# A change to a kernel

A Trainium2 kernel in Tile for eight cores. Each change is traced through the code before it is run; then its result is given, and at the end why.

## The inputs

From the reference program:

~~~python
D_MODEL = 1024
BATCH = 1
SEQ = 256
DEPTH = 4
N_MIXERS = 3
D_FF = 2816
CONV_WIDTH = 3
POOL_WINDOWS = (2, 4, 8, 16)
POOL_GROUPS = len(POOL_WINDOWS)
POOL_CH = D_MODEL // POOL_GROUPS
HEAD_DIM = 64
N_HEADS = D_MODEL // HEAD_DIM
N_KV_HEADS = 2
GQA_GROUP = N_HEADS // N_KV_HEADS
WINDOW = 128
BLOCK = 128
NUM_BUCKETS = 32
MAX_EXACT = NUM_BUCKETS // 2
MAX_DISTANCE = 128
EPS = 1e-6
N_A = (DEPTH + 2) // 3
N_B = (DEPTH + 1) // 3
N_C = DEPTH // 3
kernel_name = "interleaved_hybrid_conv_pool_swa_macaron"
_drawn_inputs = setup_float32
def setup_float32(seed: int = 0) -> dict:
    key = jax.random.key(0)
    ks = iter(jax.random.split(key, 32))
    def nrm(shape, scale):
        return jax.random.normal(next(ks), shape, jnp.float32) * scale
    def gain(shape):
        return 1.0 + nrm(shape, 0.1)
    qkv_w = (N_HEADS + 2 * N_KV_HEADS) * HEAD_DIM
    return {
        "x": nrm((BATCH, SEQ, D_MODEL), 1.0),
        "ffn1_norm": gain((DEPTH, D_MODEL)),
        "ffn1_w_in": nrm((DEPTH, D_MODEL, 2 * D_FF), D_MODEL ** -0.5),
        "ffn1_w_out": nrm((DEPTH, D_FF, D_MODEL), D_FF ** -0.5),
        "mix_norm": gain((DEPTH, D_MODEL)),
        "ffn2_norm": gain((DEPTH, D_MODEL)),
        "ffn2_w_in": nrm((DEPTH, D_MODEL, 2 * D_FF), D_MODEL ** -0.5),
        "ffn2_w_out": nrm((DEPTH, D_FF, D_MODEL), D_FF ** -0.5),
        "conv_w_in": nrm((N_A, D_MODEL, 3 * D_MODEL), D_MODEL ** -0.5),
        "conv_w": nrm((N_A, CONV_WIDTH, D_MODEL), CONV_WIDTH ** -0.5),
        "conv_w_out": nrm((N_A, D_MODEL, D_MODEL), D_MODEL ** -0.5),
        "pool_w": nrm((N_B, POOL_GROUPS, POOL_CH, POOL_CH), POOL_CH ** -0.5),
        "pool_b": nrm((N_B, D_MODEL), 0.02),
        "pool_scale": 0.5 + nrm((N_B, D_MODEL), 0.05),
        "attn_w_qkv": nrm((N_C, D_MODEL, qkv_w), D_MODEL ** -0.5),
        "attn_b_qkv": nrm((N_C, qkv_w), 0.02),
        "attn_q_norm": gain((N_C, HEAD_DIM)),
        "attn_k_norm": gain((N_C, HEAD_DIM)),
        "attn_sinks": nrm((N_C, N_HEADS), 0.5),
        "attn_w_o": nrm((N_C, N_HEADS * HEAD_DIM, D_MODEL), (N_HEADS * HEAD_DIM) ** -0.5),
        "attn_b_o": nrm((N_C, D_MODEL), 0.02),
        "rel_bias": nrm((NUM_BUCKETS, N_HEADS), 0.5),
    }
def setup_float32(seed=0):
    import zlib
    import numpy as np
    out = dict(_drawn_inputs(seed))
    spreads = {}
    factors = {'pool_b': 5.934,
     'attn_b_qkv': 3.533,
     'attn_q_norm': 3.162,
     'attn_k_norm': 3.825,
     'attn_sinks': 25.051,
     'attn_b_o': 3.751}
    for name, (base, spread) in spreads.items():
        noise = np.random.default_rng([zlib.crc32(name.encode()), seed]).standard_normal(out[name].shape)
        drawn = base * np.exp(spread * noise) if base else spread * noise
        out[name] = __import__('jax').numpy.asarray(drawn.astype(out[name].dtype))
    for name, factor in factors.items():
        out[name] = (out[name] * factor).astype(out[name].dtype)
    return out
def setup_inputs():
    return {k: jnp.asarray(v).astype(jnp.bfloat16) for k, v in setup_float32(0).items()}
~~~

## The kernel

This version passes the check below. Parts that the changes do not touch are left out, as marked.

~~~python
import math
import numpy as np
from concourse import bass, mybir
BF = mybir.dt.bfloat16
F32 = mybir.dt.float32
AF = mybir.ActivationFunctionType
ALU = mybir.AluOpType
CORES = ("core_a", "core_b", "hbm")
NT = 128
FS = 352
EPS = 1e-6
NWB = 5
SDT = F32
WINS = (2, 4, 8, 16)
def input_shard_spec():
    return {
        "x": (None, None, CORES),
        "ffn1_norm": (None, CORES),
        "mix_norm": (None, CORES),
        "ffn2_norm": (None, CORES),
        "ffn1_w_out": (None, CORES, None),
        "ffn2_w_out": (None, CORES, None),
        "conv_w": (None, None, CORES),
# ... lines 24 to 37 left out
def _tables():
    ident = np.eye(128, dtype=np.float32)
    t = np.arange(128)
    bands = np.zeros((4, 128, 3, 128), np.float32)
    for g, w in enumerate(WINS):
        src, dst = t[:, None], t[None, :]
        own = ((src <= dst) & (src > dst - w)).astype(np.float32)
        prev = (src - 128 > dst - w).astype(np.float32)
        cnt = np.minimum(t + 1, w).astype(np.float32)[None, :]
        bands[g, :, 0] = own / cnt - ident
        bands[g, :, 1] = own / w - ident
        bands[g, :, 2] = prev / w
    d = np.arange(384) - 127
    ok = (d >= 0) & (d < 128)
    onehot = np.zeros((32, 384), np.float32)
    b = _buckets(np.clip(d, 0, 127))
# ... lines 54 to 59 stand in the diff
    G = [list(range(8))]
    ident_np, bands_np, onehot_np, mask_np = _tables()
    ident_d = nc.inline_tensor(ident_np, name="t_ident")
# ... lines 63 to 69 stand in the diff
        wpool = st.enter_context(tc.sbuf_pool(name="wts", bufs=1))
        xpool = st.enter_context(tc.sbuf_pool(name="xch", bufs=1))
        apool = st.enter_context(tc.sbuf_pool(name="act", bufs=2))
# ... lines 73 to 91 stand in the diff
        nc.vector.memset(negh[:], -0.5)
        ones8 = cpool.tile([8, 1], F32, name="ones8")
        nc.vector.memset(ones8[:], 1.0 / 1024.0)
# ... lines 95 to 122 stand in the diff
            wo = wpool.tile([128, 8, 128], BF, name=f"cwo{j}")
            for b in (1, 2, 0):
                for k in range(0, 8, 2):
                    nc.sync.dma_start(
                        out=wi[:, b, k:k + 2],
                        in_=ins["conv_w_in"][j, k * 128:(k + 2) * 128, bass.ds(pid * 128 + b * 1024, 128)].rearrange("(k p) c -> p k c", p=128))
            for k in range(0, 8, 2):
                nc.sync.dma_start(out=wo[:, k:k + 2], in_=ins["conv_w_out"][j, k * 128:(k + 2) * 128].rearrange("(k p) c -> p k c", p=128))
            conv_w[j] = (wi, wo)
        P, A = {}, {}
        def raw(name, shape, src, eng=None):
            b = cpool.tile(shape, BF, name=name + "_b")
            (eng or nc.sync).dma_start(out=b[:], in_=src)
# ... lines 136 to 144 stand in the diff
            A["sink_b"] = raw("sink", [128, 2], ins["attn_sinks"][:, :].to_broadcast([128, 2]))
            A["rb_b"] = raw("rb", [32, 2], ins["rel_bias"][:, :])
            gq_b = cpool.tile([128, 2], BF, name="gq_b")
            for h in range(2):
                nc.sync.dma_start(out=gq_b[h * 64:h * 64 + 64, 0:1], in_=ins["attn_q_norm"].rearrange("o p -> p o"))
                nc.sync.dma_start(out=gq_b[h * 64:h * 64 + 64, 1:2], in_=ins["attn_k_norm"].rearrange("o p -> p o"))
            A["gq_b"] = gq_b
            bqkv = ins["attn_b_qkv"]
            ba_b = cpool.tile([128, 256], BF, name="ba_b")
            nc.sync.dma_start(out=ba_b[:, 0:128], in_=bqkv[:, bass.ds(pid * 128, 128)].to_broadcast([128, 128]))
            nc.sync.dma_start(out=ba_b[:, 128:192], in_=bqkv[:, bass.ds(kof + 1024, 64)].to_broadcast([128, 64]))
            nc.sync.dma_start(out=ba_b[:, 192:256], in_=bqkv[:, bass.ds(kof + 1152, 64)].to_broadcast([128, 64]))
            A["ba_b"] = ba_b
            oh_f = cpool.tile([32, 384], F32, name="oh_f")
            nc.sync.dma_start(out=oh_f[:], in_=onehot_d[:, :])
            mk = cpool.tile([2, 384], F32, name="mk")
            nc.sync.dma_start(out=mk[:], in_=mask_d[:, :])
            A["oh_f"], A["mk"] = oh_f, mk
            band = cpool.tile([128, 3, 128], F32, name="band")
            nc.sync.dma_start(out=band[:], in_=bands_d[bass.ds(pid // 2, 1)].rearrange("o p k c -> p (o k) c"))
            A["band"] = band
        def load_pool():
            P["w"] = wpool.tile([128, 2, 128], BF, name="plw")
            nc.sync.dma_start(out=P["w"][:], in_=ins["pool_w"][0, 0].rearrange("(k p) c -> p k c", p=128))
        def load_attn():
            wqkv = ins["attn_w_qkv"]
            kof = pid // 4 * 64
            wa = wpool.tile([128, 8, 256], BF, name="awqkv")
            wo = wpool.tile([128, 8, 128], BF, name="awo")
            for k in range(0, 8, 2):
                ks = slice(k * 128, k * 128 + 256)
                nc.sync.dma_start(out=wa[:, k:k + 2, 0:128], in_=wqkv[0, ks, bass.ds(pid * 128, 128)].rearrange("(k p) c -> p k c", p=128))
                nc.sync.dma_start(out=wa[:, k:k + 2, 128:192], in_=wqkv[0, ks, bass.ds(kof + 1024, 64)].rearrange("(k p) c -> p k c", p=128))
                nc.sync.dma_start(out=wa[:, k:k + 2, 192:256], in_=wqkv[0, ks, bass.ds(kof + 1152, 64)].rearrange("(k p) c -> p k c", p=128))
            for k in range(0, 8, 2):
                nc.sync.dma_start(out=wo[:, k:k + 2], in_=ins["attn_w_o"][0, k * 128:k * 128 + 256].rearrange("(k p) c -> p k c", p=128))
            A.update(wa=wa, wo=wo)
            A["kT"] = cpool.tile([128, 2, 128], SDT, name="kT")
            A["v"] = cpool.tile([128, 2, 64], BF, name="vtok")
        def f32copy(name, b):
# ... lines 185 to 210 stand in the diff
            bias = cpool.tile([128, 2, 256], F32, name="bias")
            nc.vector.tensor_copy(bias[:], A["brev"][:, :, ::-1])
            A["bias"] = bias
        ev = [[xpool.tile([128, 8, NT], BF, name=f"ev{s}{b}") for b in range(2)] for s in range(2)]
        rv = [[xpool.tile([128, 8, NT], BF, name=f"rv{s}{b}") for b in range(2)] for s in range(2)]
        ssv = [[xpool.tile([8, NT], F32, name=f"ssv{s}{b}") for b in range(2)] for s in range(2)]
        fin = [xpool.tile([128, 8, NT], BF, name=f"fin{s}") for s in range(2)]
        shared = [t[:] for l in ev + rv + ssv for t in l] + [t[:] for t in fin]
        bufs = {"ev": ev, "rv": rv, "ss": ssv}
        cnt = {}
        def nxt(kind, s):
# ... lines 222 to 240 stand in the diff
        zbuf = {}
        pidv = nc.vector.partition_id()
        with tc.collective(replica_groups=G, shared_outs=shared, sems=80) as cc, \
                tc.manual_schedule(engines={mybir.EngineType.PE, mybir.EngineType.DVE, mybir.EngineType.Activation, mybir.EngineType.Pool}):
            semi = iter(cc.sems)
            def bcast(dst, src, **kw):
                sem = next(semi)
                inc = cc.remote_dma_broadcast_einops(dst, src, remote_sem=sem, **kw)
                cc.wait_inc(sem, inc, acquire=[dst])
            def pow_half(o, i):
                e = negh[:, :1] if o.shape[1] == 1 else negh[:, :1].to_broadcast([128, o.shape[1]])
                nc.gpsimd.tensor_tensor(o, i, e, ALU.pow)
            def gather(s, t):
# ... lines 254 to 282 stand in the diff
                nc.tensor.matmul(mp[:], sslot[s][:], ones8[:], start=True, stop=True)
                t = apool.tile([128, 1], F32, name="rm", tag="rm")
                nc.vector.tensor_copy(t[:], mp[:])
# ... lines 286 to 292 stand in the diff
                def up(c):
                    w = 128 if c < 2 else 96
                    gp = psum.tile([128, 2, 128], F32, name="gp", tag="gu", bufs=3)
                    for k in range(8):
                        nc.tensor.matmul(gp[:, :, :w], h[s][:, k, :], win[:, k, :, c * 128:c * 128 + w], start=k == 0, stop=k == 7)
                    gps.append(gp)
                def act(c):
                    w = 128 if c < 2 else 96
                    r, gp = rcol[s], gps[c]
                    sg = apool.tile([128, 128], F32, name="sg", tag="sg", bufs=4)
                    nc.scalar.activation(sg[:, :w], gp[:, 0, :w], AF.Silu, scale=r[:])
                    gg = apool.tile([128, 128], BF, name="g", tag="g", bufs=4)
                    nc.vector.scalar_tensor_tensor(gg[:, :w], gp[:, 1, :w], r[:], sg[:, :w], ALU.mult, ALU.mult)
                    gs.append(gg)
                def down(c):
# ... lines 308 to 341 stand in the diff
                    for k in range(8):
                        nc.tensor.matmul(zp[:], half[:], dst[:, k, :], start=False, stop=k == 7)
                    xo = apool.tile([128, NT], BF, name="xo", tag="yb")
# ... lines 345 to 359 stand in the diff
                    nc.tensor.matmul(zp[:], w[:, k, :], h[s][:, k, :], start=k == 0, stop=k == 7)
                return zp
            def conv(s, j, g, gn):
                wi, wo = conv_w[j]
                cw = A["cw"]
                if s == 0:
                    zb = cpool.tile([128, 2 + 2 * NT], F32, name=f"zb{j}")
                    nc.vector.memset(zb[:, 0:2], 0.0)
                    zbuf[j] = zb
                zb = zbuf[j]
                cp = psum.tile([128, 3, NT], F32, name="cp", tag="gu", bufs=3)
                def mm(b):
                    for k in range(8):
# ... lines 373 to 407 stand in the diff
                up = psum.tile([128, NT], F32, name="utp", tag="gu", bufs=3)
# ... lines 409 to 418 stand in the diff
                    nc.tensor.matmul(zp[:], u[:], band[:, 0, :], start=True, stop=True)
# ... lines 420 to 432 stand in the diff
                qk = psum.tile([128, 256], F32, name="qk", tag="gu", bufs=3)
# ... lines 434 to 499 stand in the diff
                        nc.tensor.matmul(op[hh * 64:hh * 64 + 64, :], A["v"][:, kb, :], pts[:, hh * nk + kb, :], start=kb == 0, stop=kb == nk - 1)
# ... lines 501 to 515 stand in the diff
                tp = psum.tile([128, NT], BF, name="xt", tag="tr", bufs=1)
                nc.tensor.transpose(tp[:], xin[s][:], ident[:])
                xs = apool.tile([128, NT], BF, name="xs", tag="xs", bufs=4)
                nc.vector.tensor_scalar(xs[:], tp[:], gcol(0, 0), None, ALU.mult)
                gather(s, xs[:])
                xn = apool.tile([128, NT], F32, name="xn", tag=f"xn{s}", bufs=2)
                nc.vector.tensor_copy(xn[:], tp[:])
# ... lines 523 to 545 stand in the diff
                        yield from conv(s, i // 3, gcol(i, 2), gn)
                    elif i == 1:
                        hooks((i, "pool", s))
                        yield from poolmix(s, gcol(i, 2), gn)
# ... lines 550 to 567 stand in the diff
~~~

## The check

Each version is built for the chip and then run in the instruction-level simulator with its race detector on. The run must end, and the outputs must be finite and agree with the reference within bounds. A version can fail by a data race, a semaphore race, a deadlock, NaN or inf, wrong values, a read of memory that it has not written, or a refusal by the build. The simulator fills memory that was never written with NaN and refuses most reads of bytes that still belong to an earlier tile. Tile gives a tile its slot at its first write; tiles of one tag take their slots in the order in which the code first writes them, while other ready work may be reordered; a deadlock over slots is found when the kernel is built.

## Change 1, to the kernel above

~~~diff
--- before.py
+++ after.py
@@ -54,6 +54,58 @@
     onehot[b[ok], np.arange(384)[ok]] = 1.0
     maskrow = np.where(ok, 0.0, -1e30).astype(np.float32)
     return ident, bands, onehot, np.stack([maskrow, maskrow])
+GATH = {2: 2.0, 1: 0.2}
+SEG = {
+    "start": [(0.2, {})],
+    "ffn": [(1.05, GATH), (1.05, {}), (0.8, {}), (0.07, {2: 0.7}), (0.6, {1: 0.35, 3: 1.0}), (0.6, {3: 0.9}), (0.52, {}),
+            (0.5, {1: 2.3}), (0.07, {1: 1.0})],
+    "ffn_last": [(1.05, GATH), (1.05, {}), (0.8, {}), (0.07, {2: 0.7}), (0.6, {1: 0.35, 3: 1.0}), (0.6, {3: 0.9}), (0.52, {}),
+                 (0.5, {1: 2.3})],
+    "conv": [(1.05, GATH), (0.55, {}), (0.22, {1: 0.8}), (0.53, {1: 4.0}), (0.07, {1: 1.0})],
+    "pool": [(0.25, {2: 2.4, 1: 1.3}), (0.4, {1: 1.4}), (0.07, {1: 1.0})],
+    "attn": [(1.1, GATH), (0.44, {1: 3.4}), (0.85, {1: 0.75}), (0.2, {1: 3.6}), (0.2, {1: 0.55}), (0.53, {1: 2.0}),
+             (0.07, {1: 1.0})],
+}
+STAGES = ["start", "ffn", "conv", "ffn", "ffn", "pool", "ffn", "ffn", "attn", "ffn", "ffn", "conv", "ffn_last"]
+def _merge_order():
+    segs = [g for st in STAGES for g in SEG[st]]
+    n = len(segs)
+    def ready(i, ends):
+        r = 0.0
+        for k, lat in segs[i][1].items():
+            if k <= i:
+                r = max(r, ends[-k] + lat)
+        return r
+    layer = {(0, 0): [(0.0, 0.0, (0.0,) * 3, (0.0,) * 3, None)]}
+    for _ in range(2 * n):
+        new = {}
+        for (a, b), states in layer.items():
+            for stt in states:
+                _, t, ea, eb, path = stt
+                for h in range(2):
+                    i = (a, b)[h]
+                    if i >= n or (h == 1 and b + 2 > a and a < n):
+                        continue
+                    e = (ea, eb)[h]
+                    end = max(t, ready(i, e)) + segs[i][0]
+                    e = e[1:] + (end,)
+                    na, nb = (e, eb) if h == 0 else (ea, e)
+                    key = (a + 1 - h, b + h)
+                    sc = end
+                    for q, ee in ((key[0], na), (key[1], nb)):
+                        if q < n:
+                            sc += 0.4 * max(0.0, ready(q, ee) - end)
+                    new.setdefault(key, []).append((sc, end, na, nb, (path, h)))
+        layer = {}
+        for key, v in new.items():
+            v.sort(key=lambda z: z[0])
+            layer[key] = v[:12]
+    _, t, _, _, path = min(layer[n, n], key=lambda z: z[1])
+    order = []
+    while path:
+        path, h = path
+        order.append(h)
+    return order[::-1], n
 def kernel(tc, ins, outs):
     nc = tc.nc
     out = outs[0]
@@ -63,7 +115,6 @@
     bands_d = nc.inline_tensor(bands_np, name="t_bands")
     onehot_d = nc.inline_tensor(onehot_np, name="t_onehot")
     mask_d = nc.inline_tensor(mask_np, name="t_mask")
-    pid = nc.sync.partition_id()
     from contextlib import ExitStack
     with ExitStack() as st:
         cpool = st.enter_context(tc.sbuf_pool(name="const", bufs=1))
@@ -73,19 +124,20 @@
         psum = st.enter_context(tc.psum_pool(name="ps", bufs=1))
         dpool = st.enter_context(tc.tile_pool(name="dr", bufs=1, space=bass.MemoryType.DRAM))
         xin = [cpool.tile([128, 128], BF, name=f"xin{s}") for s in range(2)]
-        for s in range(2):
-            nc.scalar.dma_start(out=xin[s][:], in_=ins["x"][0, s * 128:(s + 1) * 128, :])
+        nc.sync.dma_start(out=xin[0][:], in_=ins["x"][0, 0:128, :])
         ident_f = cpool.tile([128, 128], F32, name="ident_f")
         nc.sync.dma_start(out=ident_f[:], in_=ident_d[:, :])
+        gains = cpool.tile([128, 3, 4], BF, name="gains")
+        norms = ("ffn1_norm", "mix_norm", "ffn2_norm")
+        for j in range(2):
+            nc.sync.dma_start(out=gains[:, j, :], in_=ins[norms[j]].rearrange("l p -> p l"))
+        nc.sync.dma_start(out=xin[1][:], in_=ins["x"][0, 128:256, :])
         ident = cpool.tile([128, 128], BF, name="ident")
         nc.vector.tensor_copy(ident[:], ident_f[:])
         half = cpool.tile([128, 128], BF, name="half")
         nc.vector.tensor_scalar(half[:], ident_f[:], 0.5, None, ALU.mult)
-        gains = cpool.tile([128, 3, 4], BF, name="gains")
-        for j, nm in enumerate(("ffn1_norm", "mix_norm", "ffn2_norm")):
-            nc.sync.dma_start(out=gains[:, j, :], in_=ins[nm].rearrange("l p -> p l"))
         gain = cpool.tile([128, 3, 4], F32, name="gain")
-        nc.vector.tensor_copy(gain[:], gains[:])
+        nc.vector.tensor_copy(gain[:, 0:2], gains[:, 0:2])
         ones_c = cpool.tile([128, 1], BF, name="ones_c")
         nc.vector.memset(ones_c[:], 1.0)
         negh = cpool.tile([128, 1], F32, name="negh")
@@ -95,28 +147,32 @@
         ones_f = cpool.tile([128, 128], F32, name="ones_f")
         nc.vector.memset(ones_f[:], 1.0)
         ffn_w = {}
-        def load_ffn(i, j):
-            nm = "ffn1" if j == 0 else "ffn2"
-            n = len(ffn_w)
-            if n < NWB:
-                win = wpool.tile([128, 8, 2, FS], BF, name=f"win{n}")
-                wout = wpool.tile([128, 3, 1024], BF, name=f"wout{n}")
-            else:
-                win, wout = list(ffn_w.values())[n - NWB]
-            src = ins[f"{nm}_w_in"]
-            kc = 2 if n == 0 else 1
+        def load_win(i, j, win, kc):
+            src = ins["ffn1_w_in" if j == 0 else "ffn2_w_in"]
             for k in range(0, 8, kc):
                 for gu in range(2):
                     nc.sync.dma_start(
                         out=win[:, k:k + kc, gu, :],
                         in_=src[i, k * 128:(k + kc) * 128, bass.ds(pid * FS + gu * 2816, FS)]
                         .rearrange("(k p) c -> p k c", p=128))
-            so = ins[f"{nm}_w_out"]
+        def load_wout(i, j, wout, cuts):
+            so = ins["ffn1_w_out" if j == 0 else "ffn2_w_out"]
             for c in range(3):
                 kk = 128 if c < 2 else 96
-                for lo, hi in ((0, 352), (352, 704), (704, 1024)):
+                for lo, hi in zip(cuts[:-1], cuts[1:]):
                     nc.sync.dma_start(out=wout[:kk, c, lo:hi], in_=so[i, c * 128:c * 128 + kk, lo:hi])
-            ffn_w[i, j] = (win, wout)
+        def ffn_bufs(i, j):
+            n = len(ffn_w)
+            if n < NWB:
+                w = (wpool.tile([128, 8, 2, FS], BF, name=f"win{n}"), wpool.tile([128, 3, 1024], BF, name=f"wout{n}"))
+            else:
+                w = list(ffn_w.values())[n - NWB]
+            ffn_w[i, j] = w
+            return w
+        def load_ffn(i, j):
+            win, wout = ffn_bufs(i, j)
+            load_win(i, j, win, 1)
+            load_wout(i, j, wout, (0, 352, 704, 1024))
         conv_w = {}
         def load_conv(j):
             wi = wpool.tile([128, 3, 8, 128], BF, name=f"cwi{j}")
@@ -136,9 +192,6 @@
             return b
         def load_small():
             kof = pid // 4 * 64
-            A["cw_b"] = cpool.tile([128, 2, 3], BF, name="cw_b")
-            for j in range(2):
-                nc.sync.dma_start(out=A["cw_b"][:, j], in_=ins["conv_w"][j].rearrange("w p -> p w"))
             A["pb_b"] = raw("pb", [128, 1], ins["pool_b"].rearrange("o p -> p o"))
             A["ps_b"] = raw("psc", [128, 1], ins["pool_scale"].rearrange("o p -> p o"))
             A["bo_b"] = raw("abo", [128, 1], ins["attn_b_o"].rearrange("o p -> p o"))
@@ -185,26 +238,48 @@
             f = cpool.tile(list(b.shape), F32, name=name)
             nc.vector.tensor_copy(f[:], b[:])
             return f
+        def load_cw():
+            A["cw_b"] = cpool.tile([128, 2, 3], BF, name="cw_b")
+            for j in range(2):
+                nc.sync.dma_start(out=A["cw_b"][:, j], in_=ins["conv_w"][j].rearrange("w p -> p w"))
+        def prep0():
+            A["cw"] = f32copy("cw", A["cw_b"])
         def prep1():
-            A["cw"] = f32copy("cw", A["cw_b"])
             P["b"], P["s"] = f32copy("pbf", A["pb_b"]), f32copy("psf", A["ps_b"])
+            P["sb"] = cpool.tile([128, 1], F32, name="psb")
+            nc.vector.tensor_tensor(P["sb"][:], P["b"][:], P["s"][:], ALU.mult)
+            P["sg"] = cpool.tile([128, 1], F32, name="psg")
+            nc.vector.tensor_tensor(P["sg"][:], P["s"][:], gain[:, 2, 1:2], ALU.mult)
+            P["sbg"] = cpool.tile([128, 1], F32, name="psbg")
+            nc.vector.tensor_tensor(P["sbg"][:], P["sb"][:], gain[:, 2, 1:2], ALU.mult)
             A["bo"] = f32copy("abof", A["bo_b"])
+            A["bog"] = cpool.tile([128, 1], F32, name="abog")
+            nc.vector.tensor_tensor(A["bog"][:], A["bo"][:], gain[:, 2, 2:3], ALU.mult)
             A["ba"] = f32copy("baf", A["ba_b"])
-            A["sink"] = f32copy("sinkf", A["sink_b"])
+            nsink = cpool.tile([128, 2], F32, name="nsink")
+            nc.vector.tensor_scalar(nsink[:], A["sink_b"][:], -1.0, None, ALU.mult)
+            A["nsink"] = nsink
+            A["sb"] = []
+            for q in range(2):
+                sb = cpool.tile([128, 2, 128 * (q + 1) + 1], F32, name=f"sb{q}")
+                nc.vector.tensor_copy(sb[:, :, 128 * (q + 1):], nsink[:].unsqueeze(2))
+                A["sb"].append(sb)
             gq_f = f32copy("gq_f", A["gq_b"])
             gqk = cpool.tile([128, 1], F32, name="gqk")
-            nc.vector.scalar_tensor_tensor(gqk[:], gq_f[:, 0:1], 0.125, gq_f[:, 1:2], ALU.mult, ALU.mult)
+            nc.vector.scalar_tensor_tensor(gqk[:], gq_f[:, 0:1], -0.125, gq_f[:, 1:2], ALU.mult, ALU.mult)
             A["gqk"] = gqk
             oh = cpool.tile([32, 384], BF, name="oh")
             nc.vector.tensor_copy(oh[:], A["oh_f"][:])
             tp = psum.tile([2, 384], F32, name="tpt", tag="sm", bufs=2)
             nc.tensor.matmul(tp[:], A["rb_b"][:], oh[:], start=True, stop=True)
             tb = cpool.tile([2, 384], F32, name="tb")
-            nc.vector.tensor_tensor(tb[:], tp[:], A["mk"][:], ALU.add)
+            nc.vector.scalar_tensor_tensor(tb[:], tp[:], -1.0, A["mk"][:], ALU.mult, ALU.subtract)
             td = dpool.tile([2, 384], F32, name="td")
             nc.sync.dma_start(out=td[:], in_=tb[:])
+            A["td"] = td
+        def load_bias():
             brev = cpool.tile([128, 2, 256], F32, name="brev")
-            tda = td[:]
+            tda = A["td"][:]
             nc.sync.dma_start(out=brev[:], in_=bass.AP(tda.tensor, tda.offset, [[1, 128], [384, 2], [1, 256]]))
             A["brev"] = brev
         def prep2():
@@ -222,19 +297,21 @@
             c = cnt.get((kind, s), 0)
             cnt[kind, s] = c + 1
             return bufs[kind][s][c % 2]
-        load_ffn(0, 0)
-        load_small()
+        w00 = ffn_bufs(0, 0)
+        load_wout(0, 0, w00[1], (0, 512, 1024))
+        nc.sync.dma_start(out=gains[:, 2, :], in_=ins[norms[2]].rearrange("l p -> p l"))
+        pid = nc.sync.partition_id()
+        load_win(0, 0, w00[0], 2)
+        load_cw()
         load_conv(0)
         load_ffn(0, 1)
+        load_small()
         load_ffn(1, 0)
         load_pool()
-        load_ffn(1, 1)
-        load_attn()
-        load_ffn(2, 0)
-        load_conv(1)
         x = [None, None]
         xg = [None, None]
         h = [None, None]
+        xb = [None, None]
         sslot = [None, None]
         rcol = [None, None]
         uT = [None, None]
@@ -254,29 +331,39 @@
                 dst = nxt("ev", s)
                 bcast(dst[:], t, repeat="R p f -> S p R f")
                 h[s] = dst
-            def newx(s, z, g):
+            def newx(s, z, g, zscale=None):
                 if g is not None:
                     xs = apool.tile([128, NT], BF, name="xs", tag="xs", bufs=4)
                     nc.vector.scalar_tensor_tensor(xs[:], z, g, xg[s][:], ALU.mult, ALU.add)
                     gather(s, xs[:])
                 xn = apool.tile([128, NT], F32, name="xn", tag=f"xn{s}", bufs=2)
-                nc.vector.tensor_tensor(xn[:], z, x[s][:], ALU.add)
+                if zscale is None:
+                    nc.vector.tensor_tensor(xn[:], z, x[s][:], ALU.add)
+                else:
+                    nc.vector.scalar_tensor_tensor(xn[:], z, zscale, x[s][:], ALU.mult, ALU.add)
                 x[s] = xn
+            def add_bias(s, b):
+                t = apool.tile([128, NT], F32, name="xb", tag=f"xb{s}", bufs=1)
+                nc.scalar.activation(t[:], x[s][:], AF.Identity, bias=b)
+                x[s] = t
             def square(s):
                 sq = apool.tile([128, NT], BF, name="sq", tag="sq", bufs=2)
                 nc.scalar.activation(sq[:], x[s][:], AF.Square)
                 return sq
-            def send_ss(s, sq, gn):
+            def send_ss(s, sq, gn, gb=None):
                 sp = psum.tile([1, NT], F32, name="sp", tag="sm", bufs=2)
                 nc.tensor.matmul(sp[:], ones_c[:], sq[:], start=True, stop=True)
                 sr = apool.tile([1, NT], F32, name="sr", tag="sr", bufs=4)
-                nc.vector.tensor_scalar(sr[:], sp[:], EPS * 128.0, None, ALU.add)
+                nc.scalar.activation(sr[:], sp[:], AF.Copy, bias=EPS * 128.0)
                 d2 = nxt("ss", s)
                 bcast(d2[:], sr[:], repeat="R p f -> S (R p) f")
                 sslot[s] = d2
                 if gn is not None:
                     g = apool.tile([128, NT], F32, name="xg", tag=f"xg{s}", bufs=2)
-                    nc.scalar.activation(g[:], x[s][:], AF.Copy, scale=gn)
+                    if gb is None:
+                        nc.scalar.activation(g[:], x[s][:], AF.Copy, scale=gn)
+                    else:
+                        nc.scalar.activation(g[:], x[s][:], AF.Identity, scale=gn, bias=gb[:])
                     xg[s] = g
             def get_rcol(s):
                 mp = psum.tile([128, 1], F32, name="mp", tag="sm", bufs=2)
@@ -286,7 +373,7 @@
                 r = apool.tile([128, 1], F32, name="rcol", tag="rcol", bufs=4)
                 pow_half(r[:], t[:])
                 rcol[s] = r
-            def ffn(s, i, j, g, gn, last=False):
+            def ffn(s, i, j, g, gn, gb=None, last=False):
                 win, wout = ffn_w[i, j]
                 gt = apool.tile([128, 3, NT], BF, name="gt", tag="gt")
                 gps, gs = [], []
@@ -308,34 +395,56 @@
                     kk = 128 if c < 2 else 96
                     for q in range(2):
                         nc.tensor.matmul(yp[q][:], gt[:kk, c, :], wout[:kk, c, q * 512:(q + 1) * 512], start=c == 0, stop=c == 2)
-                up(0)
-                yield 1.05, 0.0
-                get_rcol(s)
-                up(1)
-                act(0)
-                yield 1.05, 0.0
-                up(2)
-                act(1)
-                yield 0.8, 0.6
-                tp = psum.tile([128, 2, NT], BF, name="tp", tag="tr", bufs=1)
-                for c in range(2):
-                    nc.tensor.transpose(tp[:, c], gs[c][:], ident[:])
-                nc.vector.tensor_copy(gt[:, 0:2, :], tp[:])
-                act(2)
-                yield 0.15, 0.5
+                if (s, i, j) == (0, 0, 0):
+                    for c in range(3):
+                        gps.append(psum.tile([128, 2, 128], F32, name="gp", tag="gu", bufs=3))
+                    for k in range(8):
+                        for c in range(3):
+                            w = 128 if c < 2 else 96
+                            nc.tensor.matmul(gps[c][:, :, :w], h[s][:, k, :], win[:, k, :, c * 128:c * 128 + w], start=k == 0, stop=k == 7)
+                        if k == 3:
+                            get_rcol(s)
+                    yield
+                    act(0)
+                    yield
+                    act(1)
+                    act(2)
+                    yield
+                else:
+                    up(0)
+                    yield
+                    get_rcol(s)
+                    up(1)
+                    act(0)
+                    yield
+                    up(2)
+                    act(1)
+                    act(2)
+                    yield
+                def tr(c, eng):
+                    w = 128 if c < 2 else 96
+                    tp = psum.tile([128, NT], BF, name="tp", tag="tr", bufs=1)
+                    nc.tensor.transpose(tp[:w, :], gs[c][:, :w], ident[:])
+                    if eng == "a":
+                        nc.scalar.activation(gt[:w, c, :], tp[:w, :], AF.Copy)
+                    else:
+                        nc.vector.tensor_copy(gt[:w, c, :], tp[:w, :])
+                tr(0, "a")
+                yield
                 yp = [psum.tile([128, 512], F32, name=f"yp{q}", tag=f"y{q}", bufs=1) for q in range(2)]
+                tr(1, "v")
                 down(0)
-                tp = psum.tile([128, 2, NT], BF, name="tp", tag="tr", bufs=1)
-                nc.tensor.transpose(tp[:96, 0], gs[2][:, :96], ident[:])
-                nc.scalar.activation(gt[:96, 2, :], tp[:96, 0], AF.Copy)
+                yield
+                tr(2, "a")
                 down(1)
+                yield
                 down(2)
                 ys = apool.tile([128, 8, NT], BF, name="ys", tag="ys")
                 nc.vector.tensor_copy(ys[:, 0:4], yp[0][:].rearrange("p (a b) -> p a b", a=4))
                 nc.scalar.activation(ys[:, 4:8], yp[1][:].rearrange("p (a b) -> p a b", a=4), AF.Copy)
                 dst = nxt("rv", s)
                 bcast(dst[:], ys[:], rearrange="R p S f -> S p R f")
-                yield 1.65, 2.3
+                yield
                 zp = psum.tile([128, NT], F32, name="zp", tag="sm", bufs=2)
                 if last:
                     nc.tensor.matmul(zp[:], x[s][:], ident_f[:], start=True, stop=False)
@@ -345,15 +454,15 @@
                     nc.vector.tensor_copy(xo[:], zp[:])
                     bcast(fin[s][:], xo[:], repeat="R p f -> S p R f")
                     nc.sync.dma_start(out=out[0, s * 128:(s + 1) * 128, :], in_=fin[s][:].rearrange("p r f -> p (r f)"))
-                    yield 0.5, 0.0
+                    yield
                     return
                 for k in range(8):
                     nc.tensor.matmul(zp[:], dst[:, k, :], half[:], start=k == 0, stop=k == 7)
                 newx(s, zp[:], g)
                 sq = square(s)
-                yield 0.5, 1.1
-                send_ss(s, sq, gn)
-                yield 0.1, 0.9
+                yield
+                send_ss(s, sq, gn, gb)
+                yield
             def proj(s, w):
                 zp = psum.tile([128, NT], F32, name="zp", tag="sm", bufs=2)
                 for k in range(8):
@@ -373,35 +482,41 @@
                         nc.tensor.matmul(cp[:, b, :], wi[:, b, k, :], h[s][:, k, :], start=k == 0, stop=k == 7)
                 mm(1)
                 mm(2)
+                vs = apool.tile([128, NT], F32, name="vs", tag="vs")
+                nc.scalar.activation(vs[:], cp[:, 2], AF.Copy)
+                zr = apool.tile([128, NT], F32, name="zr", tag="zr")
+                nc.vector.tensor_tensor(zr[:], cp[:, 1], vs[:], ALU.mult)
+                yield
                 get_rcol(s)
                 dg = apool.tile([128, NT], F32, name="dg", tag="dg")
                 nc.vector.tensor_scalar(dg[:], ident_f[:], rcol[s][:], None, ALU.mult)
-                yield 1.05, 1.0
                 mm(0)
+                yield
                 rp = psum.tile([128, NT], F32, name="rp", tag="sm", bufs=2)
                 nc.tensor.matmul(rp[:], ones_f[:], dg[:], start=True, stop=True)
+                rb2 = apool.tile([128, NT], F32, name="rb2", tag="rb2")
+                nc.scalar.activation(rb2[:], rp[:], AF.Square)
                 rb = apool.tile([128, NT], F32, name="rbc", tag="rbc")
                 nc.scalar.activation(rb[:], rp[:], AF.Copy)
-                yield 0.9, 0.3
-                cv = apool.tile([128, 3, NT], F32, name="cv", tag="cv")
-                nc.vector.tensor_tensor(cv[:], cp[:], rb[:].unsqueeze(1).to_broadcast([128, 3, NT]), ALU.mult)
                 o = 2 + s * NT
-                nc.vector.tensor_tensor(zb[:, o:o + NT], cv[:, 1], cv[:, 2], ALU.mult)
+                nc.vector.tensor_tensor(zb[:, o:o + NT], zr[:], rb2[:], ALU.mult)
                 t0 = apool.tile([128, NT], F32, name="t0", tag="t0")
                 nc.vector.tensor_scalar(t0[:], zb[:, o:o + NT], cw[:, j, 2:3], None, ALU.mult)
                 t1 = apool.tile([128, NT], F32, name="t1", tag="t1")
                 nc.vector.scalar_tensor_tensor(t1[:], zb[:, o - 1:o - 1 + NT], cw[:, j, 1:2], t0[:], ALU.mult, ALU.add)
+                bw = apool.tile([128, NT], F32, name="bw", tag="bw")
+                nc.vector.tensor_tensor(bw[:], cp[:, 0], rb[:], ALU.mult)
                 t2 = apool.tile([128, NT], F32, name="t2", tag="t2")
                 nc.vector.scalar_tensor_tensor(t2[:], zb[:, o - 2:o - 2 + NT], cw[:, j, 0:1], t1[:], ALU.mult, ALU.add)
                 yb = apool.tile([128, NT], BF, name="yb", tag="yb")
-                nc.vector.tensor_tensor(yb[:], t2[:], cv[:, 0], ALU.mult)
+                nc.vector.tensor_tensor(yb[:], t2[:], bw[:], ALU.mult)
                 gather(s, yb[:])
-                yield 0.0, 3.4
+                yield
                 newx(s, proj(s, wo)[:], g)
                 sq = square(s)
-                yield 0.5, 1.1
+                yield
                 send_ss(s, sq, gn)
-                yield 0.1, 0.9
+                yield
             def poolmix(s, g, gn):
                 hn = apool.tile([128, 2, NT], BF, name="hn", tag="hn")
                 nc.vector.tensor_copy(hn[:], h[s][:, bass.ds(pidv // 2 * 2, 2), :])
@@ -409,10 +524,11 @@
                 for k in range(2):
                     nc.tensor.matmul(up[:], hn[:, k, :], P["w"][:, k, :], start=k == 0, stop=k == 1)
                 get_rcol(s)
+                add_bias(s, P["sb"][:])
                 u = cpool.tile([128, NT], F32, name=f"uT{s}")
                 nc.vector.tensor_scalar(u[:], up[:], rcol[s][:], None, ALU.mult)
                 uT[s] = u
-                yield 0.3, 1.2
+                yield
                 zp = psum.tile([128, NT], F32, name="zp", tag="sm", bufs=2)
                 band = A["band"]
                 if s == 0:
@@ -420,13 +536,11 @@
                 else:
                     nc.tensor.matmul(zp[:], u[:], band[:, 1, :], start=True, stop=False)
                     nc.tensor.matmul(zp[:], uT[0][:], band[:, 2, :], start=False, stop=True)
-                t0 = apool.tile([128, NT], F32, name="t0", tag="t0")
-                nc.vector.tensor_scalar(t0[:], zp[:], P["b"][:], P["s"][:], ALU.add, ALU.mult)
-                newx(s, t0[:], g)
+                newx(s, zp[:], P["sg"][:], P["s"][:])
                 sq = square(s)
-                yield 0.5, 1.1
+                yield
                 send_ss(s, sq, gn)
-                yield 0.1, 0.9
+                yield
             def attn(s, g, gn):
                 nk = s + 1
                 nw = nk * 128
@@ -434,66 +548,55 @@
                 for k in range(8):
                     nc.tensor.matmul(qk[:], h[s][:, k, :], A["wa"][:, k, :], start=k == 0, stop=k == 7)
                 get_rcol(s)
+                add_bias(s, A["bo"][:])
                 t = apool.tile([128, 4, 64], F32, name="qkv", tag="qkv")
                 tf = t[:].rearrange("p a b -> p (a b)")
                 nc.vector.scalar_tensor_tensor(tf, qk[:], rcol[s][:], A["ba"][:], ALU.mult, ALU.add)
                 nc.scalar.activation(A["v"][:, s, :], t[:, 3, :], AF.Copy)
                 sq = apool.tile([128, 3, 64], F32, name="qsq", tag="qsq")
-                nc.vector.tensor_tensor(sq[:], t[:, 0:3], t[:, 0:3], ALU.mult)
-                ms = apool.tile([128, 3], F32, name="ms", tag="ms")
-                nc.vector.tensor_reduce(ms[:], sq[:], mybir.AxisListType.X, ALU.add)
                 me = apool.tile([128, 3], F32, name="me", tag="me")
-                nc.vector.tensor_scalar(me[:], ms[:], 1.0 / 64.0, EPS, ALU.mult, ALU.add)
+                for c in range(3):
+                    nc.vector.tensor_tensor_reduce(sq[:, c], t[:, c], t[:, c], 1.0 / 64.0, EPS, ALU.mult, ALU.add, me[:, c:c + 1])
                 rs = apool.tile([128, 3], F32, name="rs", tag="rs")
                 pow_half(rs[:], me[:])
-                yield 1.05, 2.8
                 qn = apool.tile([128, 4, 64], F32, name="qn", tag="qn")
-                nc.vector.tensor_tensor(qn[:, 0:3], t[:, 0:3], rs[:].unsqueeze(2).to_broadcast([128, 3, 64]), ALU.mult)
-                nc.vector.tensor_copy(qn[:, 3], qn[:, 2])
+                nc.scalar.activation(qn[:, 2:4], t[:, 2:3].to_broadcast([128, 2, 64]), AF.Copy, scale=rs[:, 2:3])
+                nc.vector.tensor_tensor(qn[:, 0:2], t[:, 0:2], rs[:, 0:2].unsqueeze(2).to_broadcast([128, 2, 64]), ALU.mult)
+                yield
                 qT = apool.tile([128, NT], SDT, name="qT", tag="qT")
                 for c in range(2):
                     qp = psum.tile([128, NT], F32, name="qp", tag="sm", bufs=2)
-                    nc.tensor.transpose(qp[:], qn[:, 2 * c:2 * c + 2].rearrange("p a b -> p (a b)"), ident_f[:])
-                    if c == 0:
+                    nc.tensor.transpose(qp[:], qn[:, 2 - 2 * c:4 - 2 * c].rearrange("p a b -> p (a b)"), ident_f[:])
+                    if c == 1:
                         nc.scalar.activation(qT[:], qp[:], AF.Copy)
                     else:
                         nc.vector.tensor_scalar(A["kT"][:, s, :], qp[:], A["gqk"][:], None, ALU.mult)
+                yield
                 sc = [psum.tile([128, 256], F32, name=f"sc{hh}", tag=f"y{hh}", bufs=1) for hh in range(2)]
                 for hh in range(2):
                     ps_ = slice(hh * 64, hh * 64 + 64)
                     nc.tensor.matmul(sc[hh][:, :nw], qT[ps_, :], A["kT"][ps_, 0:nk, :], start=True, stop=True)
-                yield 0.9, 0.7
-                sb = apool.tile([128, 2, 256], F32, name="sb", tag="sb")
-                for hh in range(2):
-                    nc.vector.tensor_tensor(sb[:, hh, :nw], sc[hh][:, :nw], A["bias"][:, hh, 256 - nw:], ALU.add)
-                m = apool.tile([128, 2], F32, name="m", tag="m")
-                nc.vector.tensor_reduce(m[:], sb[:, :, :nw], mybir.AxisListType.X, ALU.max)
-                m2 = apool.tile([128, 2], F32, name="m2", tag="m2")
-                nc.vector.tensor_tensor(m2[:], m[:], A["sink"][:], ALU.max)
+                sb = A["sb"][s]
                 nm = apool.tile([128, 2], F32, name="nm", tag="nm")
-                nc.vector.tensor_scalar(nm[:], m2[:], -1.0, None, ALU.mult)
-                ds_ = apool.tile([128, 2], F32, name="ds", tag="ds")
-                nc.vector.tensor_tensor(ds_[:], A["sink"][:], nm[:], ALU.add)
                 den = apool.tile([128, 2], F32, name="den", tag="den")
-                pe = apool.tile([128, 2, 256], F32, name="pe", tag="pe")
-                for hh in range(2):
-                    nc.scalar.activation(pe[:, hh, :nw], sb[:, hh, :nw], AF.Exp, bias=nm[:, hh:hh + 1], accum_out=den[:, hh:hh + 1])
-                es = apool.tile([128, 2], F32, name="es", tag="es")
-                nc.scalar.activation(es[:], ds_[:], AF.Exp)
-                den2 = apool.tile([128, 2], F32, name="den2", tag="den2")
-                nc.vector.tensor_tensor(den2[:], den[:], es[:], ALU.add)
+                pe = apool.tile([128, 2, 257], F32, name="pe", tag="pe")
                 ri = apool.tile([128, 2], F32, name="ri", tag="ri")
-                nc.vector.reciprocal(ri[:], den2[:])
                 pn = apool.tile([128, 2, 256], BF, name="pn", tag="pn")
                 for hh in range(2):
+                    nc.vector.tensor_tensor_reduce(sb[:, hh, :nw], sc[hh][:, :nw], A["bias"][:, hh, 256 - nw:], 1.0, A["nsink"][:, hh:hh + 1], ALU.add, ALU.min, nm[:, hh:hh + 1])
+                for hh in range(2):
+                    nc.scalar.activation(pe[:, hh, :nw + 1], sb[:, hh, :], AF.Exp, scale=-1.0, bias=nm[:, hh:hh + 1], accum_out=den[:, hh:hh + 1])
+                nc.vector.reciprocal(ri[:], den[:])
+                for hh in range(2):
                     nc.vector.tensor_scalar(pn[:, hh, :nw], pe[:, hh, :nw], ri[:, hh:hh + 1], None, ALU.mult)
-                yield 0.0, 2.5
+                yield
                 pt = psum.tile([128, 4, 128], BF, name="pt", tag="gu", bufs=3)
                 for hh in range(2):
                     for kb in range(nk):
                         nc.tensor.transpose(pt[:, hh * nk + kb, :], pn[:, hh, kb * 128:(kb + 1) * 128], ident[:])
                 pts = apool.tile([128, 4, 128], BF, name="pts", tag="pts")
                 nc.vector.tensor_copy(pts[:, :2 * nk], pt[:, :2 * nk])
+                yield
                 op = psum.tile([128, NT], F32, name="op", tag="sm", bufs=2)
                 for hh in range(2):
                     for kb in range(nk):
@@ -501,15 +604,13 @@
                 ob = apool.tile([128, NT], BF, name="ob", tag="yb")
                 nc.vector.tensor_copy(ob[:], op[:])
                 gather(s, ob[:])
-                yield 0.6, 2.0
+                yield
                 zp = proj(s, A["wo"])
-                t0 = apool.tile([128, NT], F32, name="t0", tag="t0")
-                nc.vector.tensor_scalar(t0[:], zp[:], A["bo"][:], None, ALU.add)
-                newx(s, t0[:], g)
+                newx(s, zp[:], g)
                 sq = square(s)
-                yield 0.5, 1.1
+                yield
                 send_ss(s, sq, gn)
-                yield 0.1, 0.9
+                yield
             def gcol(i, j):
                 return gain[:, j, i:i + 1]
             def start(s):
@@ -523,23 +624,31 @@
                 x[s] = xn
                 sq = square(s)
                 send_ss(s, sq, gcol(0, 1))
-                yield 0.2, 2.0
+                yield
             def hooks(key):
-                if key == (0, "conv", 0):
+                if key == (0, 0, 0):
+                    nc.vector.tensor_copy(gain[:, 2], gains[:, 2])
+                elif key == (0, "conv", 0):
+                    prep0()
+                elif key == (0, 1, 0):
                     prep1()
-                elif key == (0, "conv", 1):
+                    load_ffn(1, 1)
+                    load_bias()
+                    load_attn()
+                    load_ffn(2, 0)
+                    load_conv(1)
                     load_ffn(2, 1)
                 elif key == (1, 0, 0):
+                    prep2()
+                elif key == (1, 0, 1):
                     load_ffn(3, 0)
-                elif key == (1, "pool", 0):
-                    prep2()
                 elif key == (1, 1, 0):
                     load_ffn(3, 1)
             def program(s):
                 yield from start(s)
                 for i in range(4):
                     hooks((i, 0, s))
-                    yield from ffn(s, i, 0, gcol(i, 1), gcol(i, 2))
+                    yield from ffn(s, i, 0, gcol(i, 1), gcol(i, 2), {1: P.get("sbg"), 2: A.get("bog")}.get(i))
                     gn = gcol(i + 1, 0) if i < 3 else None
                     if i in (0, 3):
                         hooks((i, "conv", s))
@@ -550,18 +659,10 @@
                     else:
                         yield from attn(s, gcol(i, 2), gn)
                     hooks((i, 1, s))
-                    yield from ffn(s, i, 1, gn, gcol(i + 1, 1) if i < 3 else None, last=i == 3)
+                    yield from ffn(s, i, 1, gn, gcol(i + 1, 1) if i < 3 else None, None, i == 3)
             progs = [program(0), program(1)]
-            live, ready, seen, now = [True, True], [0.0, 0.7], [0, 0], 0.0
-            while any(live):
-                cand = [q for q in range(2) if live[q]]
-                if len(cand) == 2 and seen[1] + 1 >= seen[0]:
-                    cand = [0]
-                q = min(cand, key=lambda c: (max(ready[c], now), ready[c]))
-                try:
-                    dur, lat = next(progs[q])
-                    now = max(now, ready[q]) + dur
-                    ready[q] = now + lat
-                    seen[q] += 1
-                except StopIteration:
-                    live[q] = False
+            order, n = _merge_order()
+            for q in order:
+                next(progs[q])
+            for p in progs:
+                assert next(p, "end") == "end"
~~~

### Trace

1. Hunks in order.
- `SEG`, `STAGES`, `_merge_order`: a static order of segments replaces the live loop.
- Set-up: `pid` is taken later; `xin`, `gains` and `gain[:, 2]` are loaded in a new order.
- `load_ffn` is split into `ffn_bufs`, `load_win` and `load_wout`.
- `load_cw`/`prep0`/`prep1`/`load_bias`: new constants `psb`, `psg`, `psbg`, `abog`, `nsink`, `sb0`, `sb1`; signs of `gqk` and `tb` flip.
- `newx`, `add_bias` (tags `xb0`, `xb1`), `send_ss` with `gb`.
- `ffn`: tile (0,0,0) interleaves three `gp`; one `tp` per chunk; `yp` stays open over three segments.
- `conv`: `vs`, `zr`, `rb2`, `bw` replace `cv`.
- `poolmix` and `attn`: bias moved into `x`; `tensor_tensor_reduce`; sink as an extra column.
- Hooks: weight loads move.

2. Does each generator yield as often as `SEG` says? `ffn` yields 3, then after `tr(0)`, `down(0)`, `down(1)`, the `rv` broadcast, `newx`, `send_ss`: 9, and `SEG["ffn"]` has 9. With `last` it is 8 against 8. `conv` gives 5/5, `poolmix` 3/3, `attn` 7/7, `start` 1/1. The total is 1 + 63 + 8 + 10 + 3 + 7 = 92. Each `next(p, "end")` then runs off the end, so the assertion holds.

3. Is the order search always completed? Stream 0 may always advance while `a < n`; stream 1 may run segment `b` if `b + 2 <= a` or `a == n`. Key (92, 92) is reached after 184 steps. `ends` has three entries and `k` is at most 3.

4. Names before use. `pid` is assigned before `load_win`, `load_conv` and `load_small`; `load_wout(0, 0, ...)` does not use it. `gain[:, 0:2]` is copied at set-up and serves `gcol(0,0)` and `gcol(0,1)`. `gain[:, 2]` is written by hook (0,0,0), before `send_ss` of that ffn reads `gcol(0,2)` and before `prep1`. `cw` is set by `prep0` at (0,"conv",0). `P.get("sbg")` is evaluated at i = 1, after `prep1` at (0,1,0). `brev` comes from `load_bias` at (0,1,0), and `prep2` reads it at (1,0,0).

5. Does a moved load overwrite weights that stream 1 still needs? At (0,1,0) `load_ffn(2, 1)` has n = 5 and takes the buffers of (0,0). Stream 0 is then at segment 15. Stream 1 must have emitted `down(2)` of ffn (0,0), so b >= 8. The lag bound in the code alone does not force that. The model's timings do favour it: conv's fourth segment waits 4.0 after its third and the next ffn waits 2.0 more, while stream 1's whole compute run is about 4.7. A minimal-time order fills that gap with stream 1, so b passes 8. `load_ffn(3, 0)` at (1,0,1) takes (0,1)'s buffers when both streams are past them. `load_ffn(3, 1)` at (1,1,0) takes (1,0)'s: stream 0 gets there about 9.3 after its own `down(2)`, stream 1 needs about 4.7. Not proven by a guard, but supported by the durations.

6. PSUM banks: `gu` 3, `tr` 1, `y0`, `y1`, `sm` 2 make 8. In tile (0,0,0) the three `gp` each own a bank, so the `start=True` of one cannot clear another's bits; the Trainium skill's PSUM page puts the clearing at one 2 KiB bank. Elsewhere one stream holds one `gp` between segments and the other at most two within one: three slots. A live `cp` plus two `gp` is three as well.

7. Can `yp` deadlock? It opens at `down(0)` (local segment 4) and is freed by `ys` after `down(2)` (segment 6). If the other stream's `down(0)` or `sc` matmul were ordered between, PE would wait on an evacuation whose matmul is behind it. The bound allows a lag of two, so stream 1's segment 4 could legally come with stream 0 at 6. Does the search choose this? Segments 5 and 6 have no stall in practice once 4 has started; the long wait (2.3) follows 6, then 2.0 more for the gather. Those waits, near 4.8, match the other stream's run of about 4.7, so streams settle near seven segments apart. Attention's `sc` is written about 10 after the preceding `down(2)`, when stream 1 is past its own. The order is not printed, so a residual risk stays.

8. Tag `g` has 4 buffers and two streams may hold six. The fifth write, on VectorE, waits for `tr(0)` of the older stream on TensorE. That transpose waits on `tp`, evacuated by ScalarE, which needs nothing from the blocked VectorE instruction. Closed. `gt` has two buffers for two streams.

9. Conv numbers. `zr = cp1 * vs` and `zb = zr * rb2` give (cp1 r)(cp2 r); `bw = cp0 * rb`. Each VectorE op has at most one PSUM input. `mm(0)` writes the bank that `vs` and `zr` read. Bank dependencies are tracked within the tile, and its `start` clears bits, not data.

10. Pool numbers. `(z + b) s + x` becomes `z s + (x + b s)`: `psb` = b s is added by `add_bias`. The gathered value is `z * psg + (x gn + psbg)`, with `gain[:, 2, 1:2]` = `gcol(1,2)`. Attention's `abog` uses `gain[:, 2, 2:3]` = `gcol(2,2)`. `xg` was made before `add_bias`, so the bias is counted once.

11. Attention signs. `gqk` holds -0.125, so `sc` is the negated score; `tb` = -tp - mk turns -1e30 into +1e30. `nm` is the minimum over `sb` and `nsink`, the negated maximum. `Exp` with scale -1 and bias `nm` gives exp(score - max). The last column of `sb0` (129) and `sb1` (257) holds `nsink`, written by `prep1`, so `den` includes the sink; `pe` is 257 wide. `me` = sum(t²)/64 + EPS if the reduction starts from its scalar, which the argument order suggests. The transposes swap: c = 0 takes `qn[:, 2:4]` into `kT`, c = 1 takes q into `qT`.

12. Exchange buffers. The number of broadcasts stays 36 per stream, 72 of 80 semaphores. Sending gather n+2 still needs data that every peer produced after reading gather n, conv and pool included, so two buffers suffice.

13. Space: new tags add about 8 KiB and removed ones free about 7, against roughly 150 KiB in use.

14. Weighing: arithmetic, names and slots close. The riskiest new access is the open `yp` pair under a search-made order, closed only by `SEG`'s durations; the overwrite in step 5 rests on the same ground. Deadlock is the likeliest failure if one exists, but the printed lines point to a pass.

Verdict before the run: it passes the check (chance of passing: 77 in 100).

### Result

The version passed the check.

## Why change 1 passed

A near version read memory that it had not written, or went out of bounds:

~~~text
concourse.bass_interp.WorkerFailure: Worker process crashed during simulation: 1 (exit code 1), 2 (exit code 1), 3 (exit code 1), 4 (exit code 1), 5 (exit code 1), 6 (exit code 1), 7 (exit code 1), 8 (exit code 1)
Worker 1 raised RuntimeError: Attempt to read data for sbuf tensor gain_123 (id: 12) accessed memory that's uninitialized
(The other workers' errors are in this exception's `raised`, and on stderr.)
~~~

From that version to this one:

~~~diff
--- before.py
+++ after.py
@@ -130,5 +130,6 @@
         gains = cpool.tile([128, 3, 4], BF, name="gains")
         norms = ("ffn1_norm", "mix_norm", "ffn2_norm")
-        nc.sync.dma_start(out=gains[:, 0, :], in_=ins[norms[0]].rearrange("l p -> p l"))
+        for j in range(2):
+            nc.sync.dma_start(out=gains[:, j, :], in_=ins[norms[j]].rearrange("l p -> p l"))
         nc.sync.dma_start(out=xin[1][:], in_=ins["x"][0, 128:256, :])
         ident = cpool.tile([128, 128], BF, name="ident")
@@ -137,5 +138,5 @@
         nc.vector.tensor_scalar(half[:], ident_f[:], 0.5, None, ALU.mult)
         gain = cpool.tile([128, 3, 4], F32, name="gain")
-        nc.vector.tensor_copy(gain[:, 0], gains[:, 0])
+        nc.vector.tensor_copy(gain[:, 0:2], gains[:, 0:2])
         ones_c = cpool.tile([128, 1], BF, name="ones_c")
         nc.vector.memset(ones_c[:], 1.0)
@@ -242,6 +243,4 @@
             for j in range(2):
                 nc.sync.dma_start(out=A["cw_b"][:, j], in_=ins["conv_w"][j].rearrange("w p -> p w"))
-            for j in (1, 2):
-                nc.sync.dma_start(out=gains[:, j, :], in_=ins[norms[j]].rearrange("l p -> p l"))
         def prep0():
             A["cw"] = f32copy("cw", A["cw_b"])
@@ -301,4 +300,5 @@
         w00 = ffn_bufs(0, 0)
         load_wout(0, 0, w00[1], (0, 512, 1024))
+        nc.sync.dma_start(out=gains[:, 2, :], in_=ins[norms[2]].rearrange("l p -> p l"))
         pid = nc.sync.partition_id()
         load_win(0, 0, w00[0], 2)
@@ -627,7 +627,6 @@
                 yield
             def hooks(key):
-                if key == (0, 0, 1):
-                    for j in (1, 2):
-                        nc.vector.tensor_copy(gain[:, j], gains[:, j])
+                if key == (0, 0, 0):
+                    nc.vector.tensor_copy(gain[:, 2], gains[:, 2])
                 elif key == (0, "conv", 0):
                     prep0()
~~~

The easy place to break was the first read of `gain[:, 1]`. `start(s)` calls `send_ss(s, sq, gcol(0, 1))`, and its `nc.scalar.activation(g[:], x[s][:], AF.Copy, scale=gn)` takes that column as scale. In the near version only `gain[:, 0]` was copied at set-up; columns 1 and 2 were written by the hook `(0, 0, 1)`, which stream 1 reaches only after both `start` calls have issued this read. Its message says that on worker 1 a read of `gain_123` "accessed memory that's uninitialized"; all eight workers exited with code 1, but the errors of the other seven are not printed. It names no instruction; in code order the activation in stream 0's `start` is the first read of a column not yet copied.

Here `nc.vector.tensor_copy(gain[:, 0:2], gains[:, 0:2])` stands at set-up, after the loop that loads both columns, so the scale is written before any `start`. Column 2 is loaded by `nc.sync.dma_start(out=gains[:, 2, :], ...)` ahead of `load_win`. It is copied by hook `(0, 0, 0)`, which runs after stream 0's `start` and before its first `ffn`. The earliest reader, `gcol(0, 2)` in the last segment of that `ffn`, comes later.

The rule comes from the simulator's message: each byte of a tile such as `gain`, read as a scale, must be written before it is read. Tile orders a read only after writes already issued in the code, so placement decides.

On a chip. No chip run of this version is shown, and a pass in the simulator leaves that open.

The trace in hindsight. Step 4 decided it, placing both copies of `gain` before their readers. Step 13 is false in "roughly 150 KiB in use": the printed tiles of `wts`, `xch` and `act` alone come to about 171 KiB, and the constants add about 22; its 8 and 7 KiB hold. Steps 5 and 7 rested on modelled durations for an order that is not printed. The pass settles that in this run no weights were overwritten too early and the `yp` pair did not deadlock. Step 11 guessed the start value of `tensor_tensor_reduce`; agreement with the reference fits that reading but does not prove it, since a start of 0 in place of an `EPS` of 1e-6 would hardly change `me`, and the shift `nm` cancels in the softmax. The counts of 92 segments and 72 semaphores recount correctly.

To carry over. When a load or copy of a constant tile is split by column and part is moved into a later hook, find the first reader of each column, including those in the start-up code of the other stream, and check that its writer is issued earlier.
